# Even mixer causal convolution: first tap computed on the scalar engine, with a two-semaphore handshake to the vector engine

A Trainium2 kernel in raw Bass, reviewed for correctness before it was run.

## The reference

~~~python
import jax, jax.numpy as jnp
from jax import lax
import numpy as np
D_MODEL = 1024
BATCH = 1
SEQ = 512
DEPTH = 2
DEC_BATCH = 8
DEC_SEQ = 16
PAST_LEN = 256
CHUNK = 64
D_PLE = 256
D_FF = 2816
N_EVEN = (DEPTH + 1) // 2
N_ODD = DEPTH // 2
H_A = 4
DK_A = 128
DV_A = 128
CONV_A = 4
QKV_A = H_A * (2 * DK_A + DV_A)
H_B = 4
DK_B = 128
DV_B = 128
CONV_C = 3
MIX_EVEN = H_A * DV_A + H_B * DV_B
EPS = 1e-6
kernel_name = "hybrid_gdn_mlstm_shortconv_stream_step"
def _even_split_sizes():
    return [QKV_A, H_A * DV_A, H_A, H_A,
            H_B * DK_B, H_B * DK_B, H_B * DV_B, H_B * DV_B, H_B, H_B]
def rmsnorm(x, g):
    xf = x.astype(jnp.float32)
    y = xf * lax.rsqrt(jnp.mean(xf * xf, axis=-1, keepdims=True) + EPS)
    return (y * g.astype(jnp.float32)).astype(x.dtype)
def l2norm(x):
    return x * lax.rsqrt(jnp.sum(x * x, axis=-1, keepdims=True) + EPS)
def swiglu(x, w_gu, w_d):
    a, b = jnp.split(x @ w_gu, 2, axis=-1)
    return (jax.nn.silu(a) * b) @ w_d
def causal_dwconv(hist, w):
    K = w.shape[0]
    T = hist.shape[1] - K + 1
    out = hist[:, 0:T] * w[0]
    for j in range(1, K):
        out = out + hist[:, j:j + T] * w[j]
    return out
def _to_chunks(a, cs):
    B, T, H = a.shape[:3]
    a = a.reshape((B, T // cs, cs, H) + a.shape[3:])
    perm = (1, 0, 3, 2) + tuple(range(4, a.ndim))
    return a.transpose(perm)
def _from_chunks(a):
    N, B, H, cs, d = a.shape
    return a.transpose(1, 0, 3, 2, 4).reshape(B, N * cs, H, d)
def gated_delta_chunked(q, k, v, beta, g, S0):
    T = q.shape[1]
    cs = min(CHUNK, T)
    dv = v.shape[-1]
    q, k, v = _to_chunks(q, cs), _to_chunks(k, cs), _to_chunks(v, cs)
    beta, g = _to_chunks(beta, cs), _to_chunks(g, cs)
    G = jnp.cumsum(g, axis=-1)
    idx = jnp.arange(cs)
    incl = idx[:, None] >= idx[None, :]
    strict = idx[:, None] > idx[None, :]
    diff = G[..., :, None] - G[..., None, :]
    gam = jnp.where(incl, jnp.exp(jnp.where(incl, diff, 0.0)), 0.0)
    kk = jnp.einsum('nbhtd,nbhsd->nbhts', k, k)
    A = jnp.eye(cs, dtype=jnp.float32) + jnp.where(strict, beta[..., :, None] * kk * gam, 0.0)
    eG = jnp.exp(G)
    rhs = jnp.concatenate([beta[..., None] * v, (beta * eG)[..., None] * k], axis=-1)
    sol = lax.linalg.triangular_solve(A, rhs, left_side=True, lower=True, unit_diagonal=True)
    u_v, w = sol[..., :dv], sol[..., dv:]
    p_qk = jnp.einsum('nbhtd,nbhsd->nbhts', q, k) * gam
    k_end = k * jnp.exp(G[..., -1:] - G)[..., None]
    gL = G[..., -1]
    def step(S, xs):
        q_c, u_v_c, w_c, p_c, eG_c, k_end_c, gL_c = xs
        u = u_v_c - jnp.einsum('bhtk,bhkv->bhtv', w_c, S)
        o = eG_c[..., None] * jnp.einsum('bhtk,bhkv->bhtv', q_c, S) + jnp.einsum('bhts,bhsv->bhtv', p_c, u)
        S = jnp.exp(gL_c)[..., None, None] * S + jnp.einsum('bhsk,bhsv->bhkv', k_end_c, u)
        return S, o
    S, o = lax.scan(step, S0, (q, u_v, w, p_qk, eG, k_end, gL))
    return _from_chunks(o), S
def mlstm_chunked(q, k, v, logi, logf, C0, n0, m0):
    T = q.shape[1]
    cs = min(CHUNK, T)
    q, k, v = _to_chunks(q, cs), _to_chunks(k, cs), _to_chunks(v, cs)
    logi, logf = _to_chunks(logi, cs), _to_chunks(logf, cs)
    b = jnp.cumsum(logf, axis=-1)
    idx = jnp.arange(cs)
    incl = idx[:, None] >= idx[None, :]
    dmat = jnp.where(incl, b[..., :, None] - b[..., None, :] + logi[..., None, :], -jnp.inf)
    dmax = jnp.max(dmat, axis=-1)
    s_qk = jnp.einsum('nbhtd,nbhsd->nbhts', q, k)
    def step(carry, xs):
        C, n, m = carry
        q_c, k_c, v_c, b_c, d_c, dmax_c, s_c = xs
        m_t = jnp.maximum(b_c + m[..., None], dmax_c)
        w_inter = jnp.exp(b_c + m[..., None] - m_t)
        w_intra = jnp.exp(d_c - m_t[..., None])
        a = s_c * w_intra
        num = w_inter[..., None] * jnp.einsum('bhtk,bhkv->bhtv', q_c, C) + jnp.einsum('bhts,bhsv->bhtv', a, v_c)
        den = w_inter * jnp.einsum('bhtk,bhk->bht', q_c, n) + jnp.sum(a, axis=-1)
        h = num / jnp.maximum(jnp.abs(den), jnp.exp(-m_t))[..., None]
        decay = w_inter[..., -1]
        kw = k_c * w_intra[..., -1, :][..., None]
        C = decay[..., None, None] * C + jnp.einsum('bhsk,bhsv->bhkv', kw, v_c)
        n = decay[..., None] * n + jnp.sum(kw, axis=-2)
        return (C, n, m_t[..., -1]), h
    (C, n, m), h = lax.scan(step, (C0, n0, m0), (q, k, v, b, dmat, dmax, s_qk))
    return _from_chunks(h), C, n, m
def even_mixer(xn, conv_st, S0, C0, n0, m0, w_in, gdn_conv_w, gdn_a_log, gdn_dt_bias, gdn_norm_w,
               mlstm_b_i, mlstm_b_f, mlstm_norm_w, w_out):
    B, T, _ = xn.shape
    f32 = jnp.float32
    splits = np.cumsum(_even_split_sizes())[:-1].tolist()
    qkv_a, z_a, beta_a, a_a, q_b, k_b, v_b, o_b, i_b, f_b = jnp.split(xn @ w_in, splits, axis=-1)
    hist = jnp.concatenate([conv_st.astype(qkv_a.dtype), qkv_a], axis=1)
    new_conv = hist[:, -(CONV_A - 1):]
    qkv_a = jax.nn.silu(causal_dwconv(hist, gdn_conv_w)).astype(f32)
    q_a, k_a, v_a = jnp.split(qkv_a, [H_A * DK_A, 2 * H_A * DK_A], axis=-1)
    q_a = l2norm(q_a.reshape(B, T, H_A, DK_A)) * (DK_A ** -0.5)
    k_a = l2norm(k_a.reshape(B, T, H_A, DK_A))
    v_a = v_a.reshape(B, T, H_A, DV_A)
    beta = jax.nn.sigmoid(beta_a.astype(f32))
    g = -jnp.exp(gdn_a_log.astype(f32)) * jax.nn.softplus(a_a.astype(f32) + gdn_dt_bias.astype(f32))
    o_a, S = gated_delta_chunked(q_a, k_a, v_a, beta, g, S0.astype(f32))
    o_a = o_a * lax.rsqrt(jnp.mean(o_a * o_a, axis=-1, keepdims=True) + EPS) * gdn_norm_w.astype(f32)
    o_a = (o_a * jax.nn.silu(z_a.astype(f32).reshape(B, T, H_A, DV_A))).reshape(B, T, H_A * DV_A)
    q_b = q_b.astype(f32).reshape(B, T, H_B, DK_B) * (DK_B ** -0.5)
    k_b = k_b.astype(f32).reshape(B, T, H_B, DK_B)
    v_b = v_b.astype(f32).reshape(B, T, H_B, DV_B)
    logi = i_b.astype(f32) + mlstm_b_i.astype(f32)
    logf = jax.nn.log_sigmoid(f_b.astype(f32) + mlstm_b_f.astype(f32))
    h_b, C, n, m = mlstm_chunked(q_b, k_b, v_b, logi, logf, C0.astype(f32), n0.astype(f32), m0.astype(f32))
    h_b = h_b * lax.rsqrt(jnp.mean(h_b * h_b, axis=-1, keepdims=True) + EPS)
    h_b = h_b.reshape(B, T, H_B * DV_B) * mlstm_norm_w.astype(f32) * jax.nn.sigmoid(o_b.astype(f32))
    out = jnp.concatenate([o_a, h_b], axis=-1).astype(xn.dtype) @ w_out
    dt = xn.dtype
    return out, (new_conv.astype(dt), S.astype(dt), C.astype(dt), n.astype(dt), m.astype(dt))
def odd_mixer(xn, conv_st, w_in, conv_w, w_out):
    h, bg, cg = jnp.split(xn @ w_in, 3, axis=-1)
    u = cg * h
    hist = jnp.concatenate([conv_st.astype(u.dtype), u], axis=1)
    new_st = hist[:, -(CONV_C - 1):]
    y = bg * causal_dwconv(hist, conv_w)
    return y @ w_out, new_st
def run_trunk(x, p, init_even, init_odd, norm_g, final_norm, ffn_w_gu, ffn_w_d, w_ple, w_ple_gate,
              w_in_even, gdn_conv_w, gdn_a_log, gdn_dt_bias, gdn_norm_w, mlstm_b_i, mlstm_b_f,
              mlstm_norm_w, w_out_even, w_in_odd, conv_c_w, w_out_odd):
    new_even, new_odd = [], []
    for i in range(DEPTH):
        j = i // 2
        x = x + 0.5 * swiglu(rmsnorm(x, norm_g[i, 0]), ffn_w_gu[i, 0], ffn_w_d[i, 0])
        xn = rmsnorm(x, norm_g[i, 1])
        if i % 2 == 0:
            y, st = even_mixer(xn, *init_even[j], w_in_even[j], gdn_conv_w[j], gdn_a_log[j], gdn_dt_bias[j],
                               gdn_norm_w[j], mlstm_b_i[j], mlstm_b_f[j], mlstm_norm_w[j], w_out_even[j])
            new_even.append(st)
        else:
            y, st = odd_mixer(xn, init_odd[j], w_in_odd[j], conv_c_w[j], w_out_odd[j])
            new_odd.append(st)
        x = x + y
        x = x + 0.5 * swiglu(rmsnorm(x, norm_g[i, 2]), ffn_w_gu[i, 1], ffn_w_d[i, 1])
        xg = rmsnorm(x, norm_g[i, 3])
        x = x + (p[i].astype(x.dtype) @ w_ple[i]) * jax.nn.sigmoid(xg @ w_ple_gate[i])
    y = rmsnorm(x, final_norm)
    st_even = [jnp.stack([s[c] for s in new_even]) for c in range(5)]
    st_odd = jnp.stack(new_odd)
    return y, st_even[0], st_even[1], st_even[2], st_even[3], st_even[4], st_odd
def setup_inputs(seed: int = 0) -> dict:
    key = jax.random.key(seed)
    ks = jax.random.split(key, 32)
    nrm = lambda k, s, sc: jax.random.normal(k, s, jnp.float32) * sc
    dt = jnp.exp(jax.random.uniform(ks[20], (N_EVEN, H_A), jnp.float32, np.log(1e-3), np.log(1e-1)))
    return {
        "x_prompt": nrm(ks[0], (BATCH, SEQ, D_MODEL), 1.0),
        "x_sample": nrm(ks[1], (DEC_BATCH, DEC_SEQ, D_MODEL), 1.0),
        "state_gdn_conv": nrm(ks[2], (N_EVEN, DEC_BATCH, CONV_A - 1, QKV_A), 1.0),
        "state_gdn_S": nrm(ks[3], (N_EVEN, DEC_BATCH, H_A, DK_A, DV_A), 0.1),
        "state_mlstm_C": nrm(ks[4], (N_EVEN, DEC_BATCH, H_B, DK_B, DV_B), 0.1),
        "state_mlstm_n": nrm(ks[5], (N_EVEN, DEC_BATCH, H_B, DK_B), 0.1),
        "state_mlstm_m": nrm(ks[6], (N_EVEN, DEC_BATCH, H_B), 1.0),
        "state_conv": nrm(ks[7], (N_ODD, DEC_BATCH, CONV_C - 1, D_MODEL), 1.0),
        "p_prompt": nrm(ks[8], (DEPTH, BATCH, SEQ, D_PLE), 1.0),
        "p_sample": nrm(ks[9], (DEPTH, DEC_BATCH, DEC_SEQ, D_PLE), 1.0),
        "norm_g": 1.0 + nrm(ks[10], (DEPTH, 4, D_MODEL), 0.02),
        "final_norm": 1.0 + nrm(ks[11], (D_MODEL,), 0.02),
        "ffn_w_gu": nrm(ks[12], (DEPTH, 2, D_MODEL, 2 * D_FF), D_MODEL ** -0.5),
        "ffn_w_d": nrm(ks[13], (DEPTH, 2, D_FF, D_MODEL), D_FF ** -0.5),
        "w_ple": nrm(ks[14], (DEPTH, D_PLE, D_MODEL), D_PLE ** -0.5),
        "w_ple_gate": nrm(ks[15], (DEPTH, D_MODEL, D_MODEL), D_MODEL ** -0.5),
        "w_in_even": nrm(ks[16], (N_EVEN, D_MODEL, sum(_even_split_sizes())), D_MODEL ** -0.5),
        "gdn_conv_w": nrm(ks[17], (N_EVEN, CONV_A, QKV_A), CONV_A ** -0.5),
        "gdn_a_log": jnp.log(jax.random.uniform(ks[18], (N_EVEN, H_A), jnp.float32, 1.0, 16.0)),
        "gdn_dt_bias": dt + jnp.log(-jnp.expm1(-dt)),
        "gdn_norm_w": 1.0 + nrm(ks[19], (N_EVEN, DV_A), 0.02),
        "mlstm_b_i": nrm(ks[21], (N_EVEN, H_B), 0.1),
        "mlstm_b_f": jnp.linspace(3.0, 6.0, H_B, dtype=jnp.float32)[None, :] + nrm(ks[22], (N_EVEN, H_B), 0.1),
        "mlstm_norm_w": 1.0 + nrm(ks[23], (N_EVEN, H_B * DV_B), 0.02),
        "w_out_even": nrm(ks[24], (N_EVEN, MIX_EVEN, D_MODEL), MIX_EVEN ** -0.5),
        "w_in_odd": nrm(ks[25], (N_ODD, D_MODEL, 3 * D_MODEL), D_MODEL ** -0.5),
        "conv_c_w": nrm(ks[26], (N_ODD, CONV_C, D_MODEL), CONV_C ** -0.5),
        "w_out_odd": nrm(ks[27], (N_ODD, D_MODEL, D_MODEL), D_MODEL ** -0.5),
    }
def reference(x_prompt, x_sample, state_gdn_conv, state_gdn_S, state_mlstm_C, state_mlstm_n, state_mlstm_m,
              state_conv, p_prompt, p_sample, norm_g, final_norm, ffn_w_gu, ffn_w_d, w_ple, w_ple_gate,
              w_in_even, gdn_conv_w, gdn_a_log, gdn_dt_bias, gdn_norm_w, mlstm_b_i, mlstm_b_f, mlstm_norm_w,
              w_out_even, w_in_odd, conv_c_w, w_out_odd):
    dt = x_prompt.dtype
    Bp = x_prompt.shape[0]
    zero_even = (jnp.zeros((Bp, CONV_A - 1, QKV_A), dt), jnp.zeros((Bp, H_A, DK_A, DV_A), dt),
                 jnp.zeros((Bp, H_B, DK_B, DV_B), dt), jnp.zeros((Bp, H_B, DK_B), dt), jnp.zeros((Bp, H_B), dt))
    init_even_p = [zero_even for _ in range(N_EVEN)]
    init_odd_p = [jnp.zeros((Bp, CONV_C - 1, D_MODEL), dt) for _ in range(N_ODD)]
    init_even_s = [(state_gdn_conv[j], state_gdn_S[j], state_mlstm_C[j], state_mlstm_n[j], state_mlstm_m[j])
                   for j in range(N_EVEN)]
    init_odd_s = [state_conv[j] for j in range(N_ODD)]
    weights = (norm_g, final_norm, ffn_w_gu, ffn_w_d, w_ple, w_ple_gate, w_in_even, gdn_conv_w, gdn_a_log,
               gdn_dt_bias, gdn_norm_w, mlstm_b_i, mlstm_b_f, mlstm_norm_w, w_out_even, w_in_odd, conv_c_w,
               w_out_odd)
    y_p, gconv_p, gS_p, mC_p, mn_p, mm_p, conv_p = run_trunk(x_prompt, p_prompt, init_even_p, init_odd_p, *weights)
    y_s, gconv_s, gS_s, mC_s, mn_s, mm_s, conv_s = run_trunk(x_sample, p_sample, init_even_s, init_odd_s, *weights)
    return (y_p, y_s, gconv_p, gS_p, mC_p, mn_p, mm_p, conv_p, gconv_s, gS_s, mC_s, mn_s, mm_s, conv_s)
_drawn_inputs = setup_inputs
def setup_inputs(seed=0):
    import zlib
    import numpy as np
    out = dict(_drawn_inputs(seed))
    spreads = {}
    factors = {'final_norm': 2.824, 'gdn_norm_w': 6.08, 'mlstm_b_i': 4.322, 'mlstm_norm_w': 6.622}
    for name, (base, spread) in spreads.items():
        noise = np.random.default_rng([zlib.crc32(name.encode()), seed]).standard_normal(out[name].shape)
        drawn = base * np.exp(spread * noise) if base else spread * noise
        out[name] = __import__('jax').numpy.asarray(drawn.astype(out[name].dtype))
    for name, factor in factors.items():
        out[name] = (out[name] * factor).astype(out[name].dtype)
    return out
~~~

## The kernel before

This version passed the check below.

Parts that the change does not touch are left out, as marked.

~~~python
import concourse.bass as bass
from concourse import mybir
from contextlib import ExitStack
def stream_step(nc, ins, outs):
    fp32 = mybir.dt.float32
    fp32r = mybir.dt.float32r
    ALU = mybir.AluOpType
    ACT = mybir.ActivationFunctionType
    P = 128
    BATCH, SEQ, D = ins["x_prompt"].shape
    DECB, DECT, _ = ins["x_sample"].shape
    DEPTH = ins["norm_g"].shape[0]
    DFF = ins["ffn_w_d"].shape[2]
    DPLE = ins["w_ple"].shape[1]
    HA, DK = ins["state_gdn_S"].shape[2:4]
    HB = ins["state_mlstm_C"].shape[2]
    assert BATCH == 1 and DECB * DECT == P and SEQ % P == 0 and HA == HB == 4 and DK == P
    T = SEQ + P
    HT = T // 2
    NTILE = T // P
    KD = D // P
    NF = DFF // P
    PARTS = [8, 8, NF - 16]
    TAU_LOAD = 3
    KP = DPLE // P
    KA, KC = ins["gdn_conv_w"].shape[1], ins["conv_c_w"].shape[1]
    EPS = 1e-6
    NA = 3 * HA
    LVL = 7
    LVLS = 4
    MW = P + 1
    ctx = ExitStack()
    with ctx:
        base = nc.sbuf_base
        arena = ctx.enter_context(nc.sbuf_tensor("arena", [P, (229344 - base - 64) // 4], fp32))
# ... lines 36 to 47 left out
        def sem(name):
            return ctx.enter_context(nc.semaphore(name))
# ... lines 50 to 53 left out
        KH = KD // 2
        NS = 7
# ... lines 56 to 58 left out
        PIECE = 4 * T
# ... lines 60 to 73 left out
        PH = PARTS[-1]
# ... lines 75 to 107 left out
        HISTA = SEQ + KA - 1 + DECB * (DECT + KA - 1)
        HISTC = SEQ + KC - 1 + DECB * (DECT + KC - 1)
        HISTB = -(-4 * HISTA // 32) * 32
        hist = at("hist", [P, HISTA], T0 + 5 * PIECE)
        ct = at("ct", [P, HISTA], T0 + 5 * PIECE + HISTB)
        root = at("root", [P, T], T0 + 5 * PIECE)
        inv = at("inv", [P, T], T0 + 5 * PIECE + HISTB)
# ... lines 115 to 124 left out
        CA, CC = KA - 1, KC - 1
        castate = at("castate", [P, NA, DECB * CA], R0)
        cacoll = at("cacoll", [P, NA, CA + DECB * CA], R0 + 4 * NA * DECB * CA)
        ccstate = sb("ccstate", [P, KD, DECB * CC])
        cccoll = at("cccoll", [P, KD, CC + DECB * CC], R0)
# ... lines 130 to 144 left out
        vec1 = sb("vec1", [P, NV1])
        vec2 = sb("vec2", [P, NV2])
        vneg = sb("vneg", [P, NV1])
        one = sb("one", [P, 1])
        eps = sb("eps", [P, 1])
        gcol = sb("gcol", [P, 8])
        GC = 64 + HA - 32
# ... lines 152 to 156 left out
        NSEG = SEQ // P + DECB
        minr = sb("minr", [4, NSEG])
        ps = [ctx.enter_context(nc.psum_tensor(f"ps{i}", [P, 2, 512], fp32)) for i in range(4)]
# ... lines 160 to 178 left out
            if q < 2:
                return [qcopy, sumsq][q][:, c * HT:(c + 1) * HT].rearrange("p (i j) -> p i j", i=4)
            a, b = (0, q - 2) if q < HA else (4, q - HA)
            return qkv[:, a + 8 * c:a + 8 * c + 4, b * 80:(b + 1) * 80]
        def o_squares(q):
            if q < HA:
                return qkv[:, q:q + 5:4, HT:T]
            return qkv[:, q:q + 9:8, HT:T]
        def norm_chunks(q, c):
            k = (q % HA * 2 + c) * 3
            return [(0, P, k), (2 * P, HT - 2 * P, k + 2), (P, P, k + 1)]
        def z_both(q):
            if q < 2:
                return [qcopy, sumsq][q][:].rearrange("p (c i j) -> p c i j", c=2, i=4)
            a, b = (0, q - 2) if q < HA else (4, q - HA)
            return qkv[:].rearrange("p (s r) t -> p s r t", r=8)[:, 0:2, a:a + 4, b * 80:(b + 1) * 80]
        def W(i):
            return W9[:, i, 0:HA * P].rearrange("p (h t) -> p h t", h=HA)
        def state_products(h):
            return bank(2 + h // 2).rearrange("p (h w t) -> p h w t", h=2, w=2)[:, h % 2]
        def V(i):
            return V8[:, i, 0:HA * P].rearrange("p (h t) -> p h t", h=HA)
        raw_loaded = [sem(f"raw_loaded{i}") for i in range(4)]
        hi_ready = sem("hi_ready")
        lo_ready = sem("lo_ready")
        job_done = sem("job_done")
        slot_free = [sem(f"slot_free{i}") for i in range(4)]
        xg_hi = sem("xg_hi")
        xg_ready = sem("xg_ready")
        pair_hi = sem("pair_hi")
        pair_lo = sem("pair_lo")
        sums_ready = sem("sums_ready")
        prod_done = sem("prod_done")
        pair_copied = sem("pair_copied")
        hid_ready = sem("hid_ready")
        hid_high = sem("hid_high")
        back_ready = sem("back_ready")
        tau_ready = sem("tau_ready")
        tau_high = sem("tau_high")
        tau_low = sem("tau_low")
        h_kept = sem("h_kept")
        h_tau_rows = sem("h_tau_rows")
        h_tau_high = sem("h_tau_high")
        h_tau_low = sem("h_tau_low")
        x_new = sem("x_new")
        x_copied = sem("x_copied")
        vec_ready = sem("vec_ready")
        sq_ready = sem("sq_ready")
        sq_added = sem("sq_added")
        sumsq_done = sem("sumsq_done")
        root_ready = sem("root_ready")
        gate_in = sem("gate_in")
        act_out = sem("act_out")
        h_ready = sem("h_ready")
        dve_own = sem("dve_own")
        act_own = sem("act_own")
        pool_own = sem("pool_own")
        pool_consts = sem("pool_consts")
        in_loaded = [sem(f"in_loaded{i}") for i in range(6)]
        out_stored = sem("out_stored")
        p_loaded = sem("p_loaded")
        emb_copied = sem("emb_copied")
        hn_sq = sem("hn_sq")
        hn_root = sem("hn_root")
        conv_in = sem("conv_in")
        conv_out = sem("conv_out")
        row_in = sem("row_in")
        row_act = sem("row_act")
        rows_ready = sem("rows_ready")
        coll_ready = sem("coll_ready")
        coll_out = sem("coll_out")
        states_loaded = sem("states_loaded")
        states_done = sem("states_done")
        hn_used = sem("hn_used")
        z_half = sem("z_half")
        z_out = sem("z_out")
        z_scaled = sem("z_scaled")
        z_act = sem("z_act")
        o_new = sem("o_new")
        o_squared = sem("o_squared")
        o_summed = sem("o_summed")
        o_root = sem("o_root")
        o_inverse = sem("o_inverse")
        o_broad = sem("o_broad")
        o_used = sem("o_used")
        o_gated = sem("o_gated")
        o_high = sem("o_high")
        v_spread = sem("v_spread")
        c_product = sem("c_product")
        num_done = sem("num_done")
        u_first = sem("u_first")
        o_kept = sem("o_kept")
        gcol_kept = sem("gcol_kept")
        c_added = sem("c_added")
        s_added = sem("s_added")
        p_kept = sem("p_kept")
        n_moved = sem("n_moved")
        c_loaded = sem("c_loaded")
        m_final = sem("m_final")
        y_in = sem("y_in")
        y_copied = sem("y_copied")
        col_root = sem("col_root")
        y_dve = sem("y_dve")
        y_act = sem("y_act")
        tail_done = sem("tail_done")
        tail_gate = sem("tail_gate")
        tail_sigmoid = sem("tail_sigmoid")
        tail_x = sem("tail_x")
        tail_square = sem("tail_square")
# ... lines 288 to 293 left out
        TAIL = [(0, 3), (3, NTILE)]
# ... lines 295 to 307 left out
        Z_D = {1: 0, 2: 2, 3: 2, 4: 2, 5: 2, 6: 4}
        ml_pe, ml_act, ml_dve = sem("ml_pe"), sem("ml_act"), sem("ml_dve")
        ML_PE = "gates qin qk floor vt kin kt num den up0 up1".split()
        ML_ACT = "gates qin floor vt kin kt den".split()
        ML_DVE = "gates qk q out up0 up1".split()
        ms_pe, ms_act, ms_dve = sem("ms_pe"), sem("ms_act"), sem("ms_dve")
        MS_PE = "gates qin qk floor kend vt kt den nsum".split()
        MS_ACT = "gates qin floor kend vt kt den".split()
        MS_DVE = "gates qk q nq kend n out".split()
# ... lines 317 to 456 left out
        HN_LAG = NA - 2 * HA
# ... lines 458 to 473 left out
        Z_ORDER = [0, 1, 2, 4, 3, 5, 6, 7]
# ... lines 475 to 486 left out
        Y_LAG = 2
# ... lines 488 to 545 left out
        NB = len(blocks)
        core_stage = next(s for s in stages if s["kind"] == "core")
        GROUPS = [(0, 2), (2, 5), (5, 6), (6, 7)]
        ORDER = [0, 1, 2, 3, 4, 5, 6]
# ... lines 550 to 579 left out
        PLAIN_SLOTS = range(3, 7)
# ... lines 581 to 659 left out
        def _(sp):
# ... lines 661 to 701 left out
            load_x(1)
            sp.dma_start(castage[0:DECB * CA, :], ins["state_gdn_conv"][0].rearrange("b t c -> (b t) c")).then_inc(in_loaded[2], 16)
            sp.dma_start(ccstage[0:DECB * CC, :], ins["state_conv"][0].rearrange("b t c -> (b t) c")).then_inc(in_loaded[2], 16)
            with nc.allow_non_contiguous_dma(reason="a few words of gate parameters"):
# ... lines 706 to 712 left out
            for s in stages:
# ... lines 714 to 719 left out
                elif s["kind"] in ("down", "ple", "odd_in", "even_in"):
# ... lines 721 to 732 left out
                    if s["kind"] == "even_in":
                        sp.wait_ge(coll_out, 1)
                        sp.dma_start(outs["gdn_conv_p"][0, 0], castout[0:CA, :]).then_inc(out_stored, 16)
                        sp.dma_start(outs["gdn_conv_s"][0].rearrange("b t c -> (b t) c"), castout[CA:CA + DECB * CA, :]).then_inc(out_stored, 16)
                    if s["kind"] == "odd_in":
                        sp.wait_ge(coll_out, 2)
# ... lines 739 to 834 left out
        def _(pe):
# ... lines 836 to 870 left out
            def mm_pair(p, s, first):
                jx, jy = pair_job[p]
                X, Y = ps[jx % 4], ps[jy % 4]
# ... lines 874 to 896 left out
            def mm_down(p, s, first):
                jx, jy = pair_job[p]
                X, Y = ps[jx % 4], ps[jy % 4]
# ... lines 900 to 1056 left out
            def delta_tile(s, filled, t):
                L = LVL
# ... lines 1059 to 1141 left out
            def sample_tile():
                t, w = NTILE - 1, DECT
                L = LVLS
# ... lines 1145 to 1260 left out
            def sample_num(h):
                w = DECT
                q = qkv[:, 8:8 + HB, tile(NTILE - 1)]
                hs = h * P
                if h == 0:
                    pe.wait_ge(ms_act, MS_ACT.index("vt") + 1)
                    pe.wait_ge(ms_dve, MS_DVE.index("q") + 1)
                pe.matmul(bank(7)[:, hs:hs + P], VS(5)[:, h], VS(3)[:, h], start=True, stop=False)
                for b in range(DECB):
                    last = pe.matmul(bank(7)[:, hs + b * w:hs + (b + 1) * w], stc[:, h, b, 0:P], q[:, h, b * w:(b + 1) * w],
                                     start=False, stop=(b == DECB - 1))
                last.then_inc(num_done, 1)
            def sample_part(part):
# ... lines 1274 to 1296 left out
                elif part == "den":
                    pe.wait_ge(ms_act, MS_ACT.index("kt") + 1)
                    pe.wait_ge(ms_dve, MS_DVE.index("nq") + 1)
                    for h in range(HB):
                        hs = h * P
                        pe.matmul(bank(6)[:, hs:hs + P], one[:].to_broadcast([P, P]), VS(3)[:, h], start=True, stop=False)
                        last = pe.matmul(bank(6)[:, hs:hs + P], one[:].to_broadcast([P, P]), VS(7)[:, h], start=False, stop=True)
                else:
                    pe.wait_ge(z_out, 4 * (NTILE - 1))
# ... lines 1306 to 1359 left out
            for s in stages:
                kind = s["kind"]
                if kind == "load":
# ... lines 1363 to 1372 left out
                    for q in range(KD):
# ... lines 1374 to 1378 left out
                        if q == KD - 1:
                            pe.wait_ge(in_loaded[1], 4 * 16)
                            pe.wait_ge(in_loaded[2], 2 * 16)
                            tposes(s["cs"], [(0, b * DECB * CA, castage[0:DECB * CA, b * P:(b + 1) * P]) for b in range(NA)] +
                                   [(1, b * DECB * CC, ccstage[0:DECB * CC, b * P:(b + 1) * P]) for b in range(KD)] +
                                   [(1, KD * DECB * CC, vstage[0:NV2, 1, :])])
# ... lines 1385 to 1474 left out
        def _(act):
# ... lines 1476 to 1512 left out
            def x_back(t, j, g):
                i = j // 2
                if i >= 2:
                    act.wait_ge(tau_ready, KH * t + i - 1)
                act.activation(xg_back[:, i % 2], x[:, j, HT:T], ACT.Copy, scale=vec1[:, g + j:g + j + 1]).then_inc(back_ready, 1)
            def tau_round(t, i):
                act.wait_ge(tau_ready, KH * t + i + 1)
                act.copy(tau_hi[:, i], tau_row[:, i]).then_inc(tau_high, 1)
            def x_high(p, j, g):
                act.activation(side(p)[0][:, j, :], x[:, j, :], ACT.Copy, scale=vec1[:, g + j:g + j + 1]).then_inc(xg_hi, 1)
            def produce(p, j, g, ready=x_new, last=False):
                act.wait_ge(ready, 8 * (p - 1) + j + 1 if ready is x_new else j + 1)
# ... lines 1525 to 1531 left out
                elif g is None:
                    act.activation(yg[:, j, :], x[:, j, :], ACT.Copy, scale=vec1[:, DEPTH * 4 * KD + j:DEPTH * 4 * KD + j + 1]).then_inc(y_in, 1)
            def y_copy(s, q):
                j = s["y"][q]
# ... lines 1536 to 1539 left out
            def tail(s):
# ... lines 1541 to 1547 left out
                def scale_square(unit, o, part):
                    act.wait_ge(tail_x, unit)
                    act.activation(yg[:, o, cols(part)], x[:, o, cols(part)], ACT.Copy, scale=vec1[:, g + o:g + o + 1]).then_inc(tail_scaled, 1)
                    act.activation([qcopy, stt][o % 2][:, cols(part)], x[:, o, cols(part)], ACT.Square).then_inc(tail_square, 1)
                def y_part(unit, q, part):
# ... lines 1553 to 1578 left out
                act.wait_ge(y_shared, 3)
                act.activation(ystage[:, NTILE - 1, :], ystage[:, NTILE - 1, :], ACT.Copy, scale=gcol[:, NTILE - 1:NTILE]).then_inc(y_act, 1)
            def norm_root(s):
                j = s["norm"]
# ... lines 1583 to 1595 left out
            def mlstm_part(t, part):
# ... lines 1597 to 1608 left out
                elif part == "kt":
                    act.wait_ge(ml_act, ml(ML_ACT, t, "kin"))
                    for h in range(HB):
                        last = act.activation(V(6)[:, h], heads(6)[:, h], ACT.Copy, scale=kcol[:, h:h + 1])
                else:
                    last = act.activation(V(7), heads(6), ACT.Abs)
                last.then_inc(ml_act, 1)
            for s in stages:
# ... lines 1617 to 1655 left out
                elif kind == "gu":
# ... lines 1657 to 1676 left out
                    def copies(p, after_first, after_second):
                        jx, jy = pair_job[p]
                        X, Y = ps[jx % 4], ps[jy % 4]
# ... lines 1680 to 1747 left out
                            if q:
                                high(q - 1)
                        copies(p, gate_and_weights, tile_before)
                        if more:
                            for g in range(1, 4):
                                prep_pair(p + 1, g)
                        else:
                            prep(n0 + 1)
                        if q - 2 in [e for e, _ in s["rounds"]]:
                            taus_high(round_of(s, q - 2))
                    if not s["rounds"]:
                        gate(count - 1)
                        high(count - 1)
                    else:
                        for d in range(KD // 2):
                            p = s["d0"] + d
                            def plain_weights():
                                if d < 2:
                                    prep_pair(p, 4)
                            def gate_or_weights():
                                if d == 0:
                                    gate(count - 1)
                                    return
                                if d == 1:
                                    prep_pair(p, 2)
                                    prep_pair(p, 3)
                                prep_pair(p + 1, 0)
                            if d == 1:
                                act.wait_ge(h_ready, s["hbase"] + count)
                            copies(p, plain_weights, gate_or_weights)
                            if d == 0:
                                high(count - 1)
                                prep_pair(p + 1, 0)
                            for g in [(1,), (1, 4, 2, 3), (1, 4, 2, 3), (1, 2, 3)][d]:
                                prep_pair(p + 1, g)
                elif kind == "down":
                    for o in range(KD):
                        prep_next(s["n0"] + o, 2)
                        if "pT" in s and o == KD - 1:
                            prep_next(s["n0"] + KD, 2)
                        if s["last"]:
                            produce(s["prod"], o, s["g"])
                        if s["tau"] is not None:
                            if o % 2 == 0:
                                x_back(s["tau"], o, s["g"])
                            if o % 2 == 0 and o:
                                tau_round(s["tau"], o // 2 - 1)
                    prep_rest(s["n0"] + KD - 1)
                elif kind == "even_in":
                    n = s["n0"]
                    for b in range(NA):
                        prep_next(n + b, 2)
                        if b == 0:
                            norm_root(s)
                        act.wait_ge(conv_in, b + 1)
                        pos = s["pos"][b]
                        act.activation(qkv[:, pos, 0:SEQ], ct[:, 0:SEQ], ACT.Silu)
                        act.activation(qkv[:, pos, SEQ:T].rearrange("p (b t) -> p b t", t=DECT),
                                       ct[:, SEQ + CA:HISTA].rearrange("p (b t) -> p b t", t=DECT + CA)[:, :, 0:DECT],
                                       ACT.Silu).then_inc(conv_out, 1)
                    prep_next(n + NA, 2)
                    prep_next(n + NA + 1, 2)
                    act.wait_ge(row_in, 1)
                    own(act.activation(R1[0:4, :], R1[0:4, :], ACT.Sigmoid).then_inc(act_own, 1), act_own)
                    own(act.activation(small[0:4, 4:5], small[0:4, 0:1], ACT.Exp).then_inc(act_own, 1), act_own)
                    rows_ = [(dt_[0:4, 0:T], hf_[0:4, 0:T], sq_[0:4, 0:T], small[0:4, 1:2], 1.0),
                             (fg_[0:4, 0:T], hi_[0:4, 0:T], ct_[0:4, 0:T], small[0:4, 5:6], -1.0)]
                    for a, b_, c, bias, sgn in rows_:
                        own(act.activation(b_, a, ACT.Abs, bias=bias, scale=sgn).then_inc(act_own, 1), act_own)
                    for a, b_, c, bias, sgn in rows_:
                        own(act.activation(b_, b_, ACT.Exp, scale=-1.0).then_inc(act_own, 1), act_own)
                    prep_next(n + NA + 2, 2)
                    for a, b_, c, bias, sgn in rows_:
                        own(act.activation(b_, b_, ACT.Ln, bias=1.0).then_inc(act_own, 1), act_own)
                        own(act.activation(c, a, ACT.Relu, bias=bias, scale=sgn).then_inc(row_act, 1), row_act)
                    for b in range(NA):
                        q = b - HN_LAG
                        if q >= 0:
                            if q == 0:
                                act.wait_ge(conv_out, NA)
                            head_squares(s, q, s["l2"], qkv[:, q, :])
                        if b >= 2:
                            prep_next(n + NA + 1 + b, 2)
                        if q >= 0:
                            head_root(s, q, s["l2"][q], 1.0)
                elif kind == "core":
                    z0 = s["z0"]
                    def z_copy(half):
                        i, c = half // 2, half % 2
                        j = block_job[z0 + i]
                        if c:
                            act.wait_ge(job_done, done_at(j))
                        else:
                            act.wait_ge(z_half, i + 1)
                        act.copy(z_at(Z_ORDER[i], c), bank([5, 5, 4, 5][half % 4])[:, 0:HT].rearrange("p (i j) -> p i j", i=4)).then_inc(z_out, 1)
                        if c:
                            act.sem_inc(slot_free[j % 4], 1)
                    for t in range(NTILE - 1):
                        L = LVL
                        li, l2 = (LVL - 1) * t, (LVL - 2) * t
                        prep(z0 + [2, 3, 5, 7][t])
                        act.wait_ge(core["expin"], t + 1)
                        act.activation(W(1), W(1), ACT.Exp).then_inc(core["gam"], 1)
                        act.activation(W(2), heads(1), ACT.Exp)
                        act.activation(kcol[:, 4:8], gcols[:, GC - HA:GC], ACT.Exp).then_inc(core["eg"], 1)
                        z_copy(4 * t)
                        for l in range(1, L):
                            act.wait_ge(core["m1"], li + l)
                            act.copy(W(8), heads(0)).then_inc(core["m1c"], 1)
# ... lines 1857 to 1870 left out
                    def spread_state(h):
                        if h == 2:
                            act.wait_ge(c_product, 1)
                        for b in range(DECB):
                            last = act.activation(spread_v(h)[:, b, :], VS(5)[:, h], ACT.Copy, scale=bmask[:, b:b + 1])
                        last.then_inc(v_spread, 1)
                    def spread_correction(h):
                        act.wait_ge(c_product, 2) if h == 1 else act.wait_ge(core["sup"], h - 1)
                        for b in range(DECB):
                            last = act.activation(spread_u(h)[:, b, :], W(1)[:, h], ACT.Copy, scale=bmask[:, b:b + 1])
                        last.then_inc(core["uexp"], 1)
                    def o_square(first):
# ... lines 1883 to 1992 left out
        def _(dve):
# ... lines 1994 to 2218 left out
            def sample_tile():
# ... lines 2220 to 2224 left out
                L = LVLS
# ... lines 2226 to 2318 left out
                def normalise(q_):
                    o = qkv[:, 16 + q_, :]
                    w_ = vec2[:, NV2 - 1:NV2] if q_ < HA else vec2[:, c1 + q_ - HA:c1 + q_ - HA + 1]
                    out = ps[3] if q_ < HA else ps[1 + q_ % 2]
                    dve.wait_ge(o_broad, q_ + 1)
# ... lines 2324 to 2405 left out
            for s in stages:
                kind = s["kind"]
                if kind == "load":
# ... lines 2409 to 2440 left out
                    done(j)
                    o1(dve.tensor_copy(castate[:].rearrange("p a b -> p (a b)"), ps[j % 4][:, 0, 0:NA * DECB * CA]))
                    o1(dve.tensor_copy(ccstate[:].rearrange("p a b -> p (a b)"), ps[j % 4][:, 1, 0:KD * DECB * CC]))
                    o1(dve.tensor_copy(vec2[:], ps[j % 4][:, 1, KD * DECB * CC:KD * DECB * CC + NV2]))
                    free(j)
                    for q in range(KD - 3, KD):
# ... lines 2447 to 2649 left out
                            down_x(p - 1, 2 * d - 1, 1)
                            sums_4(p + 1)
                            pair_low(p + 1, 1)
                elif kind == "down":
                    for o in range(KD):
                        j = block_job[s["n0"] + o]
                        done(j)
                        sm = x_new if s["last"] else dve_own
                        if s["scale"] < 0:
                            mul(halves(ut[:]), P2(j), halves(r[:]))
                            free(j)
                            own(dve.scalar_tensor_tensor(x[:, o, :], ut[:], s["scale"], x[:, o, :], ALU.mult, ALU.add).then_inc(sm, 1), sm)
                        else:
                            own(dve.scalar_tensor_tensor(halves(x[:, o, :]), P2(j), s["scale"], halves(x[:, o, :]),
                                                         ALU.mult, ALU.add).then_inc(sm, 1), sm)
                            free(j)
                        if s["tau"] is not None and o == 0:
                            dve.wait_ge(out_stored, s["stored"] * 16)
                        if s["last"]:
                            produce(s["prod"], o, s["g"])
                        if s["tau"] is not None:
                            if o % 2:
                                tau_sums(s["tau"], o // 2, s["g"])
                            elif o:
                                tau_rest(s["tau"], o // 2 - 1)
                        pair_ahead(s["n0"] + o)
                        if o == 1 and "pT" in s:
                            for q, j in enumerate(s["pT"]):
                                done(j)
                                for c, z in ((0, slice(0, SEQ)), (1, slice(SEQ, T))):
                                    w = z.stop - z.start
                                    high, low = s["hid"]
                                    o1(dve.tensor_copy(high[:, PH + q, z], ps[j % 4][:, c, 0:w]))
                                    sm = h_ready if c else dve_own
                                    own(dve.tensor_tensor(low[:, PH + q, z], ps[j % 4][:, c, 0:w], high[:, PH + q, z].bitcast(fp32),
                                                          ALU.subtract).then_inc(sm, 1), sm)
                                free(j)
                elif kind == "even_in":
                    n = s["n0"]
                    NR = CA + DECB * CA
                    hs = hist[:, SEQ + CA:HISTA].rearrange("p (b t) -> p b t", t=DECT + CA)
                    dve.wait_ge(pool_consts, 1)
                    o1(dve.memset(hist[:, 0:CA], 0.0))
                    for b in range(NA):
                        j = block_job[n + b]
                        if b == 0:
                            norm_recip(s)
                        done(j)
                        p_ = ps[j % 4]
                        mul(hist[:, CA:CA + HT], p_[:, 0, 0:HT], r[:, 0:HT])
                        mul(hist[:, CA + HT:CA + SEQ], p_[:, 1, 0:SEQ - HT], r[:, HT:SEQ])
                        mul(hs[:, :, CA:], p_[:, 1, SEQ - HT:HT].rearrange("p (b t) -> p b t", t=DECT),
                            r[:, SEQ:T].rearrange("p (b t) -> p b t", t=DECT))
                        free(j)
                        o1(dve.tensor_copy(hs[:, :, 0:CA], castate[:, b, :].rearrange("p (b t) -> p b t", t=CA)))
                        o1(dve.tensor_copy(cacoll[:, b, 0:CA], hist[:, SEQ:SEQ + CA]))
                        sm = coll_ready if b == NA - 1 else dve_own
                        own(dve.tensor_copy(cacoll[:, b, CA:].rearrange("p (b t) -> p b t", t=CA), hs[:, :, DECT:]).then_inc(sm, 1), sm)
                        C = HISTA - CA
                        if b:
                            dve.wait_ge(conv_out, b)
                        o1(dve.tensor_scalar(ct[:, 0:C], hist[:, 0:C], vec2[:, b:b + 1], None, ALU.mult))
                        for w in range(1, KA):
                            sm = conv_in if w == KA - 1 else dve_own
                            own(dve.scalar_tensor_tensor(ct[:, 0:C], hist[:, w:w + C], vec2[:, w * NA + b:w * NA + b + 1],
                                                         ct[:, 0:C], ALU.mult, ALU.add).then_inc(sm, 1), sm)
                    dve.wait_ge(conv_out, NA)
                    j = block_job[n + NA]
                    done(j)
                    o1(dve.memset(R1[:], 0.0))
                    for q, dst in enumerate((R1, dt_, ig_, fg_)):
                        mul(halves(dst[0:4, :]), ps[j % 4][32 * q:32 * q + 4, :, 0:HT], halves(r[32 * q:32 * q + 4, :]))
                    free(j)
                    dve.wait_ge(in_loaded[3], 5 * 16)
                    own(dve.tensor_scalar(small[0:4, 5:6], small[0:4, 3:4], -1.0, None, ALU.mult).then_inc(row_in, 1), row_in)
                    for j, a, b in ((s["coll"][0], 0, 8), (s["coll"][1], 8, NA)):
                        done(j)
                        for c in range((b - a) // 4):
                            sm = dve_own
                            last = dve.tensor_copy(castout[0:NR, (a + 4 * c) * P:(a + 4 * c + 4) * P], ps[j % 4][0:NR, c, :])
                            if b == NA:
                                own(last.then_inc(coll_out, 1), coll_out)
                            else:
                                o1(last)
                        free(j)
                    reset = sumsq[0:4, :]
                    R = lambda t_: t_[0:4, 0:T]
                    NP = SEQ // P
                    def seg(row, last=False):
                        a = row[:, 0:SEQ].rearrange("p (c t) -> p c t", t=P)
                        b = row[:, SEQ:T].rearrange("p (c t) -> p c t", t=DECT)
                        return (a[:, :, P - 1:P], b[:, :, DECT - 1:DECT]) if last else (a, b)
                    def resets():
                        o1(dve.memset(pS[:], 0.0))
                        o1(dve.memset(pC[:], 0.0))
                        o1(dve.memset(R2[:], 0.0))
                        o1(dve.memset(reset, 1.0))
                        o1(dve.memset(reset[:, 0:SEQ].rearrange("p (c t) -> p c t", t=P)[:, :, 0:1], 0.0))
                        o1(dve.memset(reset[:, SEQ:T].rearrange("p (c t) -> p c t", t=DECT)[:, :, 0:1], 0.0))
                    def decay_rows():
                        dve.wait_ge(row_act, 1)
                        o1(dve.tensor_scalar(small[0:4, 6:7], small[0:4, 4:5], -1.0, None, ALU.mult))
                        o1(dve.tensor_tensor(R(hf_), R(hf_), R(sq_), ALU.add))
                        o1(dve.tensor_scalar(R(dt_), R(hf_), small[0:4, 6:7], None, ALU.mult))
                        o1(dve.tensor_tensor_scan(R(hf_), reset, R(dt_), 0.0, ALU.mult, ALU.add))
                        o1(dve.tensor_copy(R1[32:36, :], R(hf_)))
                        for dst, row, end in zip(seg(R1[64:68, :]), seg(R(hf_)), seg(R(hf_), True)):
                            o1(dve.tensor_tensor(dst, end.to_broadcast(row.shape), row, ALU.subtract))
                    def forget_rows():
                        dve.wait_ge(row_act, 2)
                        o1(dve.scalar_tensor_tensor(R(fg_), R(hi_), -1.0, R(ct_), ALU.mult, ALU.subtract))
                        o1(dve.tensor_scalar(R(ig_), R(ig_), small[0:4, 2:3], None, ALU.add))
                        o1(dve.tensor_tensor_scan(R(sq_), reset, R(fg_), 0.0, ALU.mult, ALU.add))
                        o1(dve.tensor_tensor_scan(ct_[0:4, 0:SEQ], fg_[0:4, 0:SEQ], ig_[0:4, 0:SEQ], 0.0, ALU.add, ALU.max))
                        for b in range(DECB):
                            z = slice(SEQ + b * DECT, SEQ + (b + 1) * DECT)
# ... lines 2766 to 2838 left out
                elif kind == "odd_in":
                    n = s["n0"]
                    hs = hist[:, SEQ + CC:HISTC].rearrange("p (b t) -> p b t", t=DECT + CC)
                    o1(dve.memset(hist[:, 0:CC], 0.0))
                    for b in range(KD):
                        ja, jb = block_job[n + 2 * b], block_job[n + 2 * b + 1]
# ... lines 2845 to 2851 left out
                        free(jb)
                        mul(hist[:, CC:CC + SEQ], gt[:, 0:SEQ], ut[:, 0:SEQ])
                        mul(hs[:, :, CC:], gt[:, SEQ:T].rearrange("p (b t) -> p b t", t=DECT),
                            ut[:, SEQ:T].rearrange("p (b t) -> p b t", t=DECT))
                        o1(dve.tensor_copy(hs[:, :, 0:CC], ccstate[:, b, :].rearrange("p (b t) -> p b t", t=CC)))
                        o1(dve.tensor_copy(cccoll[:, b, 0:CC], hist[:, SEQ:SEQ + CC]))
                        sm = coll_ready if b == KD - 1 else dve_own
                        own(dve.tensor_copy(cccoll[:, b, CC:].rearrange("p (b t) -> p b t", t=CC), hs[:, :, DECT:]).then_inc(sm, 1), sm)
                        C = HISTC - CC
                        wc = lambda w: vec2[:, KA * NA + w * KD + b:KA * NA + w * KD + b + 1]
                        o1(dve.tensor_scalar(ct[:, 0:C], hist[:, 0:C], wc(0), None, ALU.mult))
                        for w in range(1, KC):
                            o1(dve.scalar_tensor_tensor(ct[:, 0:C], hist[:, w:w + C], wc(w), ct[:, 0:C], ALU.mult, ALU.add))
                        o1(dve.tensor_copy(sig[:, b, 0:SEQ], ct[:, 0:SEQ]))
                        o1(dve.tensor_copy(sig[:, b, SEQ:T].rearrange("p (b t) -> p b t", t=DECT),
                                           ct[:, SEQ + CC:HISTC].rearrange("p (b t) -> p b t", t=DECT + CC)[:, :, 0:DECT]))
                    for b in range(KD):
                        j = block_job[n + 2 * KD + b]
# ... lines 2870 to 2872 left out
                        if b == 0:
                            NR = CC + DECB * CC
# ... lines 2875 to 2884 left out
def kernel(**inputs):
# ... lines 2886 to 2890 left out
    for name, value in inputs.items():
        a = np.ascontiguousarray(value)
        arrays["in_" + name] = a
        ins[name] = nc.dram_tensor("in_" + name, a.shape, mybir.dt.from_np(a.dtype), kind="ExternalInput").ap()
# ... lines 2895 to 2901 left out
    outs = {k: nc.dram_tensor("out_" + k, tuple(v), mybir.dt.float32, kind="ExternalOutput").ap() for k, v in shapes.items()}
# ... lines 2903 to 2906 left out
~~~

## The change

The vector engine carries most of the work of the `even_in` stage, so the first of the four convolution taps, `hist * w[0]`, moves to the scalar engine as a scaled `ACT.Copy` into `ct`. The vector engine signals `hist_ready` when a block's history row is complete, the scalar engine answers with `tap_out`, and the vector engine then adds the other three taps. The per-trip `conv_out` wait goes away, because the scalar engine now makes the first write of `ct` and does so after its own Silu reads of the previous block.

~~~diff
--- before.py
+++ after.py
@@ -229,8 +229,9 @@
         root_ready = sem("root_ready")
         gate_in = sem("gate_in")
         act_out = sem("act_out")
         h_ready = sem("h_ready")
+        hist_ready, tap_out = sem("hist_ready"), sem("tap_out")
         dve_own = sem("dve_own")
         act_own = sem("act_own")
         pool_own = sem("pool_own")
         pool_consts = sem("pool_consts")
@@ -1798,8 +1799,10 @@
                     for b in range(NA):
                         prep_next(n + b, 2)
                         if b == 0:
                             norm_root(s)
+                        act.wait_ge(hist_ready, b + 1)
+                        act.activation(ct[:, 0:HISTA - CA], hist[:, 0:HISTA - CA], ACT.Copy, scale=vec2[:, b:b + 1]).then_inc(tap_out, 1)
                         act.wait_ge(conv_in, b + 1)
                         pos = s["pos"][b]
                         act.activation(qkv[:, pos, 0:SEQ], ct[:, 0:SEQ], ACT.Silu)
                         act.activation(qkv[:, pos, SEQ:T].rearrange("p (b t) -> p b t", t=DECT),
@@ -2700,16 +2703,14 @@
                         mul(hist[:, CA + HT:CA + SEQ], p_[:, 1, 0:SEQ - HT], r[:, HT:SEQ])
                         mul(hs[:, :, CA:], p_[:, 1, SEQ - HT:HT].rearrange("p (b t) -> p b t", t=DECT),
                             r[:, SEQ:T].rearrange("p (b t) -> p b t", t=DECT))
                         free(j)
-                        o1(dve.tensor_copy(hs[:, :, 0:CA], castate[:, b, :].rearrange("p (b t) -> p b t", t=CA)))
+                        own(dve.tensor_copy(hs[:, :, 0:CA], castate[:, b, :].rearrange("p (b t) -> p b t", t=CA)).then_inc(hist_ready, 1), hist_ready)
                         o1(dve.tensor_copy(cacoll[:, b, 0:CA], hist[:, SEQ:SEQ + CA]))
                         sm = coll_ready if b == NA - 1 else dve_own
                         own(dve.tensor_copy(cacoll[:, b, CA:].rearrange("p (b t) -> p b t", t=CA), hs[:, :, DECT:]).then_inc(sm, 1), sm)
                         C = HISTA - CA
-                        if b:
-                            dve.wait_ge(conv_out, b)
-                        o1(dve.tensor_scalar(ct[:, 0:C], hist[:, 0:C], vec2[:, b:b + 1], None, ALU.mult))
+                        dve.wait_ge(tap_out, b + 1)
                         for w in range(1, KA):
                             sm = conv_in if w == KA - 1 else dve_own
                             own(dve.scalar_tensor_tensor(ct[:, 0:C], hist[:, w:w + C], vec2[:, w * NA + b:w * NA + b + 1],
                                                          ct[:, 0:C], ALU.mult, ALU.add).then_inc(sm, 1), sm)
~~~

## The check

The check is the build for the chip, then a run in the instruction-level simulator with its race detector on. The run must end, and the outputs must be finite and agree with the reference within bounds. The ways it can end:

A. it passes
B. a data race: two accesses to the same memory (SBUF, PSUM or DRAM) that nothing orders, a PSUM bank conflict among them
C. a semaphore race: a wait that different increments can meet, or an increment or clear that is not ordered with a wait and can change what the wait sees
D. deadlock or hang: instructions wait on each other for ever, whether the build finds the cycle, the simulator stops, or the run times out
E. NaN or inf turns up in an output or on the way
F. wrong values: finite, but they differ from the reference by more than the check allows
G. a read of memory that was never written or still holds another tile's data, or an access out of bounds
H. the build refuses the kernel: no space, an operand or instruction that the hardware rules do not allow, or a check of the builder such as low-precision accumulation
I. the chip stops the program with an error

## The review, before the run

**Most doubtful: reuse of `ct` across trips.** Before, DVE overwrote `ct` only after `dve.wait_ge(conv_out, b)`, that is, after both Silus of trip b-1. Now ACT's tap of trip b is the first writer, and only ACT program order separates it from the Silu reads of trip b-1. `hist_ready` adds nothing here, because DVE no longer observes `conv_out` inside the loop.

This is a write after a read on one engine. The TensorE page of the Trainium skill calls the ScalarE queue strict FIFO. The VectorE page's measured same-engine hazard is a read after a write, which is not this case.

The passing version already trusts ACT order for reads. `z_copy` reads PSUM with `act.copy(...)` and then runs `act.sem_inc(slot_free[j % 4], 1)` with no wait on `z_out`. The first Silu also carries no increment and is covered by the second one's `conv_out`. The place still deserves the least trust, since a stricter detector could report it.

**Remaining orders on `ct`.**
- DVE taps 1 to 3 of trip b follow `dve.wait_ge(tap_out, b + 1)`. That increment comes from an ACT instruction after the Silus of b-1, so the DVE writes are also ordered after those reads.
- The Silu of trip b follows `act.wait_ge(conv_in, b + 1)`, raised by the last DVE tap. The ACT tap reaches that Silu through `tap_out`, DVE and `conv_in`, so there is no unwaited read after write.
- The tap of b+1 overwrites DVE's result of trip b. ACT has already passed `conv_in` at b+1.
- At b = 0 the region was shared with earlier stages. `hist_ready` follows everything DVE had observed before its old first write; only two `cacoll` copies lay between.

**`hist`.** The pieces are written by `mul`, and the last write is the `castate` copy, which now carries `hist_ready`. DVE completes each piece in turn, so the increment covers the whole row. DVE rewrites `hist` in trip b+1 only after waiting `tap_out` b+1 in trip b, so ACT's read is finished. The `cacoll` copies only read `hist` beside ACT.

**`vec2`.** DVE wrote it in the load stage with an owned copy, and `hist_ready` carries that order to ACT.

**Counts.** NA = 12 and there is one even layer. `hist_ready` and `tap_out` each rise once per trip, from one engine each, to 12. The waits are b+1, from 1 to 12. `conv_out` still reaches 12 for `dve.wait_ge(conv_out, NA)`. `own(..., hist_ready)` uses the form already used for `conv_in`, `row_in` and `coll_out`. The change adds two semaphores.

**Deadlock.** In trip b ACT waits for `hist_ready`, which needs PE job n+b. The old `conv_in` wait needed the same job. At b = 0 `norm_root` still precedes the wait, so `norm_recip` can proceed.

DVE now also waits for ACT's `prep_next(n + b, 2)`. DVE has already run `free(j)` for job n+b, so PE's wait for that PSUM slot needs no more from DVE. The visible `even_in` DVE loop makes no weight pieces. No cycle appears.

**Shapes and uninitialised reads.** HISTA = 512 + 3 + 8·19 = 667, so the tap covers columns 0 to 663. All were written: 0 to 2 by memset, 3 to 514 by `mul`, and the rest by `hs`. The last Silu column is 515 + 7·19 + 15 = 663, inside the range.

**Operands and numerics.** `ACT.Copy` with a `[P, 1]` scale is used elsewhere with `vec1`. The ScalarE page says the engine computes in fp32 as `scale * in + bias`, so the tap remains one fp32 product. `vec2[:, b:b + 1]` is the same w = 0 column as before.

Chances: A 0.81, B 0.10, C 0.01, D 0.03, E 0.01, F 0.02, G 0.01, H 0.01, I 0.00.

Forecast: A

## The result

The version failed with a data race.

~~~text
RaceCondition: Single-core race (core 0)
WRITE(ct_97) without proper synchronization with prior op READ(ct_97) which is Activation instruction #345, but this WRITE is only synchronized with Activation instructions through #344.
Prior Instruction I-21533 : ACT Activation wait:S[conv_in]>=1 out=[dt.float32@qkv_55_set:[[15360, 128], [1, 512]]] in=[dt.float32@ct_97_set:[[667, 128], [1, 512]], 0, 1, 0] func=ActivationFunctionType.Silu 
Current Instruction I-21539 : ACT Activation wait:S[hist_ready]>=2 out=[dt.float32@ct_97_set:[[667, 128], [1, 664]]] in=[dt.float32@hist_96_set:[[667, 128], [1, 664]], 0, dt.float32@vec2_122_set+1:[[77, 128], [1, 1]], 0] func=ActivationFunctionType.Copy  update:S[tap_out]++1
~~~

## The repair

A later version passed the same check. Against the failing version:

~~~diff
--- before.py
+++ after.py
@@ -1794,18 +1794,20 @@
                             if o % 2 == 0 and o:
                                 tau_round(s["tau"], o // 2 - 1)
                     prep_rest(s["n0"] + KD - 1)
                 elif kind == "even_in":
                     n = s["n0"]
                     for b in range(NA):
                         prep_next(n + b, 2)
                         if b == 0:
                             norm_root(s)
+                        if b:
+                            act.wait_ge(conv_out, b)
                         act.wait_ge(hist_ready, b + 1)
                         act.activation(ct[:, 0:HISTA - CA], hist[:, 0:HISTA - CA], ACT.Copy, scale=vec2[:, b:b + 1]).then_inc(tap_out, 1)
                         act.wait_ge(conv_in, b + 1)
                         pos = s["pos"][b]
                         act.activation(qkv[:, pos, 0:SEQ], ct[:, 0:SEQ], ACT.Silu)
                         act.activation(qkv[:, pos, SEQ:T].rearrange("p (b t) -> p b t", t=DECT),
                                        ct[:, SEQ + CA:HISTA].rearrange("p (b t) -> p b t", t=DECT + CA)[:, :, 0:DECT],
                                        ACT.Silu).then_inc(conv_out, 1)
                     prep_next(n + NA, 2)
~~~

## Why

**The fault.** The change made ACT the first writer of `ct` in each trip of the `even_in` loop and deleted the only wait in that loop on the previous trip's Silu reads. Those lines on DVE were `if b:` and `dve.wait_ge(conv_out, b)`. The wait added before the new writer on ACT is `act.wait_ge(hist_ready, b + 1)`, and `hist_ready` says nothing about the previous trip's Silus.

**How the message comes about.** The prior instruction carries `wait:S[conv_in]>=1`. The wait in the code is `b + 1`, so this is the first Silu of trip 0, reading `ct` columns 0 to 511. The current instruction carries `wait:S[hist_ready]>=2`, so it is the tap of trip 1. It writes 664 columns from column 0 and therefore covers everything that Silu read.

The waits give the tap of trip 1 the following knowledge:
1. In trip 0 ACT issues the tap, which raises `tap_out` to 1.
2. DVE passes `dve.wait_ge(tap_out, b + 1)`, adds three taps and raises `conv_in` to 1.
3. ACT runs the two Silus of trip 0. The second raises `conv_out` to 1, and nobody waits for it inside the loop.
4. DVE goes on to trip 1, rewrites `hist` and raises `hist_ready` to 2. The last ACT event it has observed is the `tap_out` increment of step 1.
5. ACT waits for `hist_ready` at 2 and writes `ct`.

The newest ACT instruction known through this chain is the tap of trip 0. In code order the next ACT activation after that tap is the Silu. This fits "only synchronized with Activation instructions through #344" against a read at #345. That #344 is the tap is read from the code; the tool does not print it.

Both instructions are on ACT, so program order places the read first. The detector does not accept program order here. It wants a semaphore by which the read's completion reaches the writer.

**The repair.** It adds two lines before the tap, `if b:` and `act.wait_ge(conv_out, b)`. At trip b the count b means that the second Silu of trip b-1 has completed. The repaired version passes, so the check takes that increment as covering the first Silu too, although only the second carries it. ACT waits on a count raised by its own earlier instruction, so no cycle arises. The guard leaves out trip 0, which has no Silu before it.

DVE's later taps had this order already, since they follow `tap_out`, which comes from an ACT instruction after those Silus. The repair makes the tap wait until the second Silu has completed, so it is more than a way to quiet the check. The repair contains no other lines. The `hist_ready` and `tap_out` handshake and the counts were left as they were.

**Not settled.** Only one pair is reported. The second Silu of trip 0, and the Silus of the later trips except the last, stand in the same relation to the next tap, but no message names them. Whether the failing version would have given right numbers is not shown.

## On a chip

Nothing shown settles it: one skill page calls the ScalarE queue strict FIFO, and another says that back-to-back ACTIVATEs overlap by about 93 ns, but neither measures a later ACT write against an earlier ACT read. The code puts the second Silu, 128 columns long, between the reported read and the next tap, so damage to that read looks unlikely. That is an inference from the code, not a measurement.

## The review in hindsight

The review went to the right place and named the very pair the tool reports, but forecast a pass, with 0.10 for B. It wrote, correctly, "This is a write after a read on one engine." The step that went wrong came next: it took the order of the ScalarE queue as enough and noted that the measured hazard on one engine is a read after a write. That argues about the chip, while the check is a race detector, and no line showed that the detector accepts queue order alone between a read and a later write on one engine.

The precedents did not support the step either. `act.sem_inc(slot_free[j % 4], 1)` is a release signal to another engine. The first Silu being covered by the second one's `conv_out` was likewise a release to DVE. Neither is a case of ACT overwriting what ACT has just read.

The code gave warnings before any run. Dependent ACT instructions in the same stage are chained through `own(act.activation(...).then_inc(act_own, 1), act_own)`, so this kernel does not seem to rely on ACT order for them, though those pairs are reads after writes and the body of `own` is not printed. The review had itself written that "`hist_ready` adds nothing here". Following the semaphores alone from the tap of trip 1 back to the Silu of trip 0 finds no path.

Its counts, shapes and deadlock arguments are not contradicted by the runs shown.

## What to carry to other kernels

When an operation moves to another engine, list every wait that guarded the old first write and give each one to the new writer, even if the reads it guarded are now on that same engine. In the check run above, program order on one engine did not count as order between a read and a later overwrite; in the repaired version's run, a wait on the completion semaphore of a later read on that engine, the second Silu, did. Off TensorE, trace the order through waits and explicit drains alone, and treat a deleted wait as unproven until another wait or an explicit drain carries the same fact.
